# A change to a kernel

A Trainium2 kernel in Tile. Each change is traced through the code before it is run; then its result is given, and at the end why.

## The inputs

From the reference program:

~~~python
D_MODEL = 1024
BATCH = 1
SEQ = 1024
DEPTH = 2
EXPAND = 2
D_INNER = EXPAND * D_MODEL
N_HEADS = 8
HEAD_QK = D_MODEL // N_HEADS
HEAD_V = D_INNER // N_HEADS
QK_W = N_HEADS * HEAD_QK
CONV_K = 4
CHUNK = 64
NORM_EPS = 1e-6
N_MIXERS = 2
N_GDN = (DEPTH + 1) // 2
N_MLSTM = DEPTH // 2
GDN_IN = 2 * QK_W + 2 * D_INNER + 2 * N_HEADS
MLSTM_IN = 2 * QK_W + 3 * D_INNER + 2 * N_HEADS
kernel_name = 'hybrid_gdn_mlstm_interleaved'
_drawn_inputs = setup_inputs
def setup_inputs(seed: int = 0) -> dict:
    key = jax.random.key(seed)
    ks = jax.random.split(key, 16)
    nrm = jax.random.normal
    x = nrm(ks[0], (BATCH, SEQ, D_MODEL), jnp.float32)
    norm_w = 1.0 + 0.02 * nrm(ks[1], (DEPTH, D_MODEL), jnp.float32)
    final_norm_w = 1.0 + 0.02 * nrm(ks[2], (D_MODEL,), jnp.float32)
    gdn_w_in = nrm(ks[3], (N_GDN, D_MODEL, GDN_IN), jnp.float32) * D_MODEL ** -0.5
    gdn_conv_w = nrm(ks[4], (N_GDN, CONV_K, 2 * QK_W + D_INNER), jnp.float32) * CONV_K ** -0.5
    gdn_a_log = jnp.log(jax.random.uniform(ks[5], (N_GDN, N_HEADS), jnp.float32, 1.0, 16.0))
    dt = jnp.exp(jax.random.uniform(ks[6], (N_GDN, N_HEADS), jnp.float32, jnp.log(1e-3), jnp.log(1e-1)))
    gdn_dt_bias = dt + jnp.log(-jnp.expm1(-dt))
    gdn_norm_w = 1.0 + 0.02 * nrm(ks[7], (N_GDN, HEAD_V), jnp.float32)
    gdn_w_out = nrm(ks[8], (N_GDN, D_INNER, D_MODEL), jnp.float32) * D_INNER ** -0.5
    mlstm_w_in = nrm(ks[9], (N_MLSTM, D_MODEL, MLSTM_IN), jnp.float32) * D_MODEL ** -0.5
    mlstm_conv_w = nrm(ks[10], (N_MLSTM, CONV_K, 2 * QK_W), jnp.float32) * CONV_K ** -0.5
    mlstm_i_bias = 0.1 * nrm(ks[11], (N_MLSTM, N_HEADS), jnp.float32)
    mlstm_f_bias = jnp.linspace(3.0, 6.0, N_HEADS, dtype=jnp.float32)[None, :] + 0.1 * nrm(ks[12], (N_MLSTM, N_HEADS), jnp.float32)
    mlstm_norm_w = 1.0 + 0.02 * nrm(ks[13], (N_MLSTM, HEAD_V), jnp.float32)
    mlstm_w_out = nrm(ks[14], (N_MLSTM, D_INNER, D_MODEL), jnp.float32) * D_INNER ** -0.5
    return {'x': x, 'norm_w': norm_w, 'final_norm_w': final_norm_w,
            'gdn_w_in': gdn_w_in, 'gdn_conv_w': gdn_conv_w, 'gdn_a_log': gdn_a_log, 'gdn_dt_bias': gdn_dt_bias,
            'gdn_norm_w': gdn_norm_w, 'gdn_w_out': gdn_w_out,
            'mlstm_w_in': mlstm_w_in, 'mlstm_conv_w': mlstm_conv_w, 'mlstm_i_bias': mlstm_i_bias,
            'mlstm_f_bias': mlstm_f_bias, 'mlstm_norm_w': mlstm_norm_w, 'mlstm_w_out': mlstm_w_out}
def setup_inputs(seed=0):
    import zlib
    import numpy as np
    out = dict(_drawn_inputs(seed))
    spreads = {}
    factors = {'final_norm_w': 7.719, 'gdn_norm_w': 5.015, 'mlstm_i_bias': 64.0, 'mlstm_norm_w': 33.368}
    for name, (base, spread) in spreads.items():
        noise = np.random.default_rng([zlib.crc32(name.encode()), seed]).standard_normal(out[name].shape)
        drawn = base * np.exp(spread * noise) if base else spread * noise
        out[name] = __import__('jax').numpy.asarray(drawn.astype(out[name].dtype))
    for name, factor in factors.items():
        out[name] = (out[name] * factor).astype(out[name].dtype)
    return out
~~~

## The kernel

This version passes the check below.

~~~python
from contextlib import ExitStack
import concourse.bass as bass
import concourse.tile as tile
from concourse import mybir
from concourse.masks import make_identity
from concourse._compat import with_exitstack
F32 = mybir.dt.float32
F32R = mybir.dt.float32r
BF16 = mybir.dt.bfloat16
AF = mybir.ActivationFunctionType
ALU = mybir.AluOpType
AX = mybir.AxisListType
PSUM = bass.MemoryType.PSUM
P = 128
T = 1024
D = 1024
NT = T // P
KT = D // P
H = 8
DK = 128
DV = 256
ET = DV // P
QK = H * DK
DI = H * DV
EPS = 1e-6
NEG = -1e30
BLK = 32
NB = P // BLK
DIAG = BLK * P + BLK
HT = 4
TH = HT * P
@with_exitstack
def hybrid_kernel(ctx, tc, x_in, norm_w, final_norm_w, gdn_w_in, gdn_conv_w, gdn_a_log, gdn_dt_bias, gdn_norm_w,
                  gdn_w_out, mlstm_w_in, mlstm_conv_w, mlstm_i_bias, mlstm_f_bias, mlstm_norm_w, mlstm_w_out, out):
    nc = tc.nc
    mm = nc.tensor.matmul
    V, A, G = nc.vector, nc.scalar, nc.gpsimd
    const = ctx.enter_context(tc.tile_pool(name="const", bufs=1))
    big = ctx.enter_context(tc.tile_pool(name="big", bufs=1))
    wp = ctx.enter_context(tc.tile_pool(name="wp", bufs=2))
    hp = ctx.enter_context(tc.tile_pool(name="hp", bufs=2))
    sp = ctx.enter_context(tc.tile_pool(name="sp", bufs=2))
    dp = ctx.enter_context(tc.tile_pool(name="dp", bufs=1, space=bass.MemoryType.DRAM))
    pw = ctx.enter_context(tc.tile_pool(name="pw", bufs=8, space=PSUM))
    banks = {"p": 2, "b": 2, "c": 2, "d": 2}
    def pwork(name, tag="b"):
        return pw.tile([P, 512], F32, tag=tag, bufs=banks[tag], name=name)
    x = [big.tile([P, D], F32, name=f"x{c}") for c in range(NT)]
    for c in range(NT):
        nc.sync.dma_start(x[c], x_in[0, c * P:(c + 1) * P, :])
        if c == 0:
            nw0 = wp.tile([P, D], F32, tag="wraw", bufs=2, name="nw0")
            nc.sync.dma_start(nw0, norm_w[0].partition_broadcast(P))
    ident = const.tile([P, P], F32, name="ident")
    make_identity(nc, ident)
    ones = const.tile([P, P], F32, name="ones")
    G.memset(ones, 1.0)
    tri = sp.tile([P, P], F32, tag="sqr", bufs=1, name="tri")
    G.affine_select(tri, ones, pattern=[[1, P]], compare_op=ALU.is_ge, fill=0.0, base=0, channel_multiplier=-1)
    tail = sp.tile([P, P], F32, tag="xs", bufs=1, name="tail")
    G.affine_select(tail, ones, pattern=[[-1, P]], compare_op=ALU.is_gt, fill=0.0, base=0, channel_multiplier=1)
    cmask = const.tile([P, P], F32, name="cmask")
    G.memset(cmask, 0.0)
    G.affine_select(cmask, cmask, pattern=[[1, P]], compare_op=ALU.is_ge, fill=NEG, base=0, channel_multiplier=-1)
    def block_mask(name, blocks):
        m = const.tile([P, P], F32, name=name)
        G.memset(m, 0.0)
        for j0, j1, i0, i1 in blocks:
            G.memset(m[:, i0:i1], 1.0)
            for base, step in ((-j0, 1), (j1 - 1, -1)):
                G.affine_select(m[:, i0:i1], m[:, i0:i1], pattern=[[0, i1 - i0]], compare_op=ALU.is_ge, fill=0.0,
                                base=base, channel_multiplier=step)
        return m
    dmask = block_mask("dmask", [(b, b + BLK, b, b + BLK) for b in range(0, P, BLK)])
    lmask = {s: block_mask(f"lmask{s}", [(b, b + s, b + s, b + 2 * s) for b in range(0, P, 2 * s)]) for s in (32, 64)}
    mhalf = const.tile([P, 8], F32, name="mhalf")
    G.memset(mhalf, -0.5)
    phalf = const.tile([P, 8], F32, name="phalf")
    G.memset(phalf, 0.5)
    junk = const.tile([P, 512], BF16, name="junk")
    def columns(src_rows, n, name):
        rows = sp.tile([n, P], F32, tag="w", name=f"{name}_rows")
        nc.scalar.dma_start(rows, src_rows)
        ps = pwork(f"{name}_ps")
        nc.tensor.transpose(ps[:, :n], rows, ident[:n, :n])
        cols = const.tile([P, n], F32, name=name)
        V.tensor_copy(cols, ps[:, :n])
        return cols
    gcw = columns(gdn_conv_w[0].rearrange("t (c p) -> (t c) p", p=P), 4 * 32, "gcw")
    mcw = columns(mlstm_conv_w[0].rearrange("t (c p) -> (t c) p", p=P), 4 * 16, "mcw")
    gnw = columns(gdn_norm_w[0].rearrange("(e p) -> e p", p=P), ET, "gnw")
    mnw = columns(mlstm_norm_w[0].rearrange("(e p) -> e p", p=P), ET, "mnw")
    alog = const.tile([P, H], F32, name="alog")
    nc.scalar.dma_start(alog, gdn_a_log[0].partition_broadcast(P))
    dtb = const.tile([P, H], F32, name="dtb")
    nc.scalar.dma_start(dtb, gdn_dt_bias[0].partition_broadcast(P))
    ibias = const.tile([P, H], F32, name="ibias")
    nc.scalar.dma_start(ibias, mlstm_i_bias[0].partition_broadcast(P))
    fbias = const.tile([P, H], F32, name="fbias")
    nc.scalar.dma_start(fbias, mlstm_f_bias[0].partition_broadcast(P))
    h_hi = big.tile([P, KT, T], F32R, name="h_hi")
    h_lo = big.tile([P, KT, T], F32R, name="h_lo")
    def rstd_of(c, name):
        s2 = sp.tile([P, 2], F32, tag="s2", bufs=4, name=f"{name}_s2")
        ss = sp.tile([P, 1], F32, tag="ss", bufs=8, name=f"{name}_ss")
        for i in range(2):
            A.activation(junk, x[c][:, i * 512:(i + 1) * 512], AF.Square, accum_out=s2[:, i:i + 1])
        V.tensor_tensor(ss, s2[:, 0:1], s2[:, 1:2], ALU.add)
        V.tensor_scalar(ss, ss, 1.0 / D, EPS, ALU.mult, ALU.add)
        G.tensor_tensor(ss, ss, mhalf[:, :1], ALU.pow)
        return ss
    def load_row(src, name):
        t = wp.tile([P, D], F32, tag="wraw", bufs=2, name=name)
        nc.sync.dma_start(t, src.partition_broadcast(P))
        return t
    def prenorm(layer, nw):
        for c in range(NT):
            rstd = rstd_of(c, f"n{layer}_{c}")
            dst = slice(c * P, (c + 1) * P)
            for i in range(2):
                ps = pwork(f"hT{layer}_{c}_{i}", "p").rearrange("p (k t) -> p k t", k=4)
                hn = hp.tile([P, 512], F32, tag="acc", bufs=3, name=f"hn{layer}_{c}_{i}")
                s = slice(i * 512, (i + 1) * 512)
                V.scalar_tensor_tensor(hn, x[c][:, s], rstd, nw[:, s], ALU.mult, ALU.mult)
                for k in range(4):
                    nc.tensor.transpose(ps[:, k, :], hn[:, k * P:(k + 1) * P], ident)
                ks = slice(i * 4, i * 4 + 4)
                A.copy(h_hi[:, ks, dst], ps)
                V.tensor_tensor(h_lo[:, ks, dst], ps, h_hi.bitcast(F32)[:, ks, dst], ALU.subtract)
    def load_w(src, shape, name):
        raw = wp.tile(shape, F32, tag="wraw", bufs=2, name=f"{name}_raw")
        nc.sync.dma_start(raw, src)
        return raw
    def split(raw, name):
        shape = list(raw.shape)
        hi = wp.tile(shape, F32R, tag="ws_hi", bufs=3, name=f"{name}_hi")
        lo = wp.tile(shape, F32R, tag="ws_lo", bufs=3, name=f"{name}_lo")
        A.copy(hi, raw)
        V.tensor_tensor(lo, raw, hi.bitcast(F32), ALU.subtract)
        return hi, lo
    def proj_t(w, c0, n, name):
        shape = [P, KT, n]
        raw = load_w(w[:, c0:c0 + n].rearrange("(k p) n -> p k n", p=P), shape, name)
        parts = [split(raw[:, kh * 4:kh * 4 + 4, :], f"{name}_{kh}") for kh in range(2)]
        res = []
        for half in range(2):
            ps = pwork(f"{name}_ps{half}", "p")
            ts = slice(half * TH, (half + 1) * TH)
            for k in range(KT):
                hi, lo = parts[k // 4]
                for i, (w_, h_) in enumerate(((hi, h_hi), (hi, h_lo), (lo, h_hi))):
                    mm(ps[:n, :], w_[:, k % 4, :], h_[:, k, ts], start=k == 0 and i == 0, stop=k == KT - 1 and i == 2)
            res.append(ps)
        return res
    def conv_silu(pss, cw, ntile, tl, dsts, name):
        col = lambda tap: cw[:, tap * ntile + tl:tap * ntile + tl + 1]
        last = None
        for half, (ps, dst) in enumerate(zip(pss, dsts)):
            A.activation(dst, ps, AF.Copy, scale=col(3))
            if half == 0:
                last = sp.tile([P, 3], F32, tag="last", bufs=3, name=f"{name}_last")
                V.tensor_copy(last, ps[:, TH - 3:])
            for d in (1, 2, 3):
                V.scalar_tensor_tensor(dst[:, d:], ps[:, :TH - d], col(3 - d), dst[:, d:], ALU.mult, ALU.add)
                if half:
                    V.scalar_tensor_tensor(dst[:, :d], last[:, 3 - d:], col(3 - d), dst[:, :d], ALU.mult, ALU.add)
            A.activation(dst, dst, AF.Silu)
    def conv_qk(w, cw, ntile, h, st, name):
        for nm, c0, tl in (("k", QK + h * DK, H + h), ("q", h * DK, h)):
            ps = proj_t(w, c0, P, f"{name}{nm}{h}")
            st[nm] = [hp.tile([P, TH], F32, tag=nm, bufs=3, name=f"{name}{nm}T{h}_{half}") for half in range(2)]
            conv_silu(ps, cw, ntile, tl, st[nm], f"{name}{nm}{h}")
    def load_wout(w, h, nw, name):
        res = []
        for e in range(ET):
            r0 = h * DV + e * P
            raw = load_w(w[r0:r0 + P, :], [P, D], f"{name}_{e}")
            hi = wp.tile([P, D], F32R, tag=f"wo_hi{e}", bufs=1, name=f"{name}_hi{e}")
            lo = wp.tile([P, D], F32R, tag=f"wo_lo{e}", bufs=1, name=f"{name}_lo{e}")
            A.activation(hi, raw, AF.Copy, scale=nw[:, e:e + 1])
            V.scalar_tensor_tensor(lo, raw, nw[:, e:e + 1], hi.bitcast(F32), ALU.mult, ALU.subtract)
            res.append((hi, lo))
        return res
    def gate_and_out(o_ps, r, gate, wo, c, name):
        g = sp.tile([P, DV], F32, tag="g", name=f"{name}_g")
        A.activation(g, o_ps[:, :DV], AF.Copy, scale=r)
        gp = pwork(f"{name}_gp", "d")
        for e in range(ET):
            nc.tensor.transpose(gp[:, e * P:(e + 1) * P], g[:, e * P:(e + 1) * P], ident)
        g3 = g.rearrange("p (e t) -> p e t", e=ET)
        V.tensor_tensor(g3, gp[:, :DV].rearrange("p (e t) -> p e t", e=ET), gate[:, :, c * P:(c + 1) * P], ALU.mult)
        ghi = sp.tile([P, ET, P], F32R, tag="ghi", name=f"{name}_ghi")
        glo = sp.tile([P, ET, P], F32R, tag="glo", name=f"{name}_glo")
        A.copy(ghi, g3)
        V.tensor_tensor(glo, g3, ghi.bitcast(F32), ALU.subtract)
        for s in range(0, D, 512):
            ps = pwork(f"{name}_out{s}", "d")
            n = 0
            for e in range(ET):
                hi, lo = wo[e]
                for a, b in ((ghi, hi), (ghi, lo), (glo, hi)):
                    mm(ps, a[:, e, :], b[:, s:s + 512], start=n == 0, stop=n == 3 * ET - 1)
                    n += 1
            V.tensor_tensor(x[c][:, s:s + 512], x[c][:, s:s + 512], ps, ALU.add)
    def rms_factor(o_ps, extra, name):
        r = sp.tile([P, 1], F32, tag="r", bufs=4, name=f"{name}_r")
        A.activation(junk[:, :DV], o_ps[:, :DV], AF.Square, accum_out=r)
        V.scalar_tensor_tensor(r, r, 1.0 / DV, extra, ALU.mult, ALU.add)
        G.tensor_tensor(r, r, mhalf[:, :1], ALU.pow)
        return r
    def log1p_exp_neg_abs(t, name):
        mk = lambda s: sp.tile([P, H * NT], F32, tag=f"lp_{s}", bufs=1, name=f"{name}_{s}")
        z, s, s2, p = mk("z"), mk("s"), mk("s2"), mk("p")
        V.scalar_tensor_tensor(z, t, -1.0, t, ALU.mult, ALU.max)
        A.activation(z, z, AF.Exp, scale=-1.0)
        V.tensor_scalar(s, z, 2.0, None, ALU.add)
        V.reciprocal(s, s)
        V.tensor_tensor(s, s, z, ALU.mult)
        V.tensor_tensor(s2, s, s, ALU.mult)
        V.tensor_scalar(p, s2, 1.0 / 17, None, ALU.mult)
        for n in (15, 13, 11, 9, 7, 5, 3):
            V.scalar_tensor_tensor(p, p, 1.0 / n, s2, ALU.add, ALU.mult)
        V.scalar_tensor_tensor(p, p, 1.0, s, ALU.add, ALU.mult)
        V.tensor_scalar(p, p, 2.0, None, ALU.mult)
        return p
    hc = lambda t: t.rearrange("p (h c) -> p h c", c=NT)
    prenorm(0, nw0)
    GA = 2 * QK + 2 * DI
    def gate_columns(w, c0, name):
        n = 2 * H
        raw = load_w(w[:, c0:c0 + n].rearrange("(k p) n -> p k n", p=P), [P, KT, n], name)
        wg = sp.tile([P, KT, 2 * n], F32R, tag="wg", bufs=1, name=f"{name}_w")
        A.copy(wg[:, :, :n], raw)
        V.tensor_tensor(wg[:, :, n:], raw, wg.bitcast(F32)[:, :, :n], ALU.subtract)
        gt_ps = pwork(f"{name}_t")
        for half in range(2):
            ps = pwork(f"{name}_ps{half}", "p")
            for k in range(KT):
                for i, h_ in enumerate((h_hi, h_lo)):
                    mm(ps[:2 * n, :], wg[:, k, :], h_[:, k, half * TH:(half + 1) * TH], start=k == 0 and i == 0,
                       stop=k == KT - 1 and i == 1)
            row = hp.tile([2 * n, TH], F32, tag="acc", bufs=3, name=f"{name}_row{half}")
            A.copy(row, ps[:2 * n, :])
            for c in range(HT):
                c_ = (half * HT + c) * 2 * n
                nc.tensor.transpose(gt_ps[:, c_:c_ + 2 * n], row[:, c * P:(c + 1) * P], ident[:2 * n, :2 * n])
        parts = gt_ps[:, :NT * 2 * n].rearrange("p (c n) -> p n c", c=NT)
        res = sp.tile([P, n, NT], F32, tag="gcols", bufs=1, name=f"{name}_c")
        V.tensor_copy(res, parts[:, :n, :])
        V.tensor_tensor(res, res, parts[:, n:, :], ALU.add)
        return res
    NG = H * NT
    gt = gate_columns(gdn_w_in[0], GA, "ggate")
    gk = lambda name: const.tile([P, H * NT], F32, name=name)
    a_t, beta = gk("a_t"), gk("beta")
    V.tensor_tensor(hc(a_t), gt[:, :H, :], dtb.unsqueeze(2).to_broadcast([P, H, NT]), ALU.add)
    A.activation(hc(beta), gt[:, H:, :], AF.Exp, scale=-1.0)
    V.tensor_scalar(beta, beta, 1.0, None, ALU.add)
    V.reciprocal(beta, beta)
    lp = log1p_exp_neg_abs(a_t, "sp")
    V.scalar_tensor_tensor(a_t, a_t, 0.0, lp, ALU.max, ALU.add)
    A.activation(alog, alog, AF.Exp)
    V.scalar_tensor_tensor(hc(a_t), hc(a_t), -1.0, alog.unsqueeze(2).to_broadcast([P, H, NT]), ALU.mult, ALU.mult)
    gcs, nlam, ekd, dec = gk("gcs"), gk("nlam"), gk("ekd"), gk("dec")
    cum = pwork("cum")
    mm(cum[:, :NG], tri, a_t, start=True, stop=True)
    mm(cum[:, NG:2 * NG], tail, a_t, start=True, stop=True)
    mm(cum[:, 2 * NG:3 * NG], ones, a_t, start=True, stop=True)
    V.tensor_copy(gcs, cum[:, :NG])
    A.activation(nlam, cum[:, :NG], AF.Exp)
    V.tensor_scalar(nlam, nlam, -1.0, None, ALU.mult)
    A.activation(ekd, cum[:, NG:2 * NG], AF.Exp)
    A.activation(dec, cum[:, 2 * NG:3 * NG], AF.Exp)
    gr_ps = pwork("gr_ps")
    nc.tensor.transpose(gr_ps[:NG, :P], gcs, ident)
    gr_sb = sp.tile([NG, P], F32, tag="rr", bufs=1, name="gr_sb")
    V.tensor_copy(gr_sb, gr_ps[:NG, :P])
    g_dram = dp.tile([H, T], F32, name="g_dram")
    nc.sync.dma_start(g_dram.rearrange("h (c t) -> (h c) t", t=P), gr_sb)
    def to_tokens(t, v, e, name):
        vp = pwork(name)
        for c in range(HT):
            nc.tensor.transpose(vp[:, c * P:(c + 1) * P], t[:, c * P:(c + 1) * P], ident)
        A.copy(v[:, :, e * P:(e + 1) * P], vp.rearrange("p (c d) -> p c d", c=HT))
    def gdn_v(h, st):
        st["v"] = [hp.tile([P, HT, DV], F32, tag="v", bufs=2, name=f"gv{h}_h{half}") for half in range(2)]
        for e in range(ET):
            ps = proj_t(gdn_w_in[0], 2 * QK + h * DV + e * P, P, f"gv{h}_{e}")
            t = [hp.tile([P, TH], F32, tag="acc", bufs=3, name=f"gvT{h}_{e}_{half}") for half in range(2)]
            conv_silu(ps, gcw, 32, 2 * H + 2 * h + e, t, f"gv{h}_{e}")
            for half in range(2):
                to_tokens(t[half], st["v"][half], e, f"gvp{h}_{e}_{half}")
        for half, v in enumerate(st["v"]):
            V.tensor_tensor(v, v, st["irk"][:, half * HT:half * HT + HT].unsqueeze(2).to_broadcast([P, HT, DV]),
                            ALU.mult)
    def gdn_z(h, st):
        st["gate"] = hp.tile([P, ET, T], F32, tag="gate", bufs=1, name=f"gz{h}")
        for e in range(ET):
            ps = proj_t(gdn_w_in[0], 2 * QK + DI + h * DV + e * P, P, f"gzp{h}_{e}")
            for half in range(2):
                A.activation(st["gate"][:, e, half * TH:(half + 1) * TH], ps[half], AF.Silu)
    def gdn_prepare(h, st):
        sk = sp.tile([P, NT], F32, tag="sk", name=f"sk{h}")
        sq = sp.tile([P, NT], F32, tag="sq", name=f"sq{h}")
        b = sp.tile([P, NT], F32, tag="b", name=f"b{h}")
        irk = sp.tile([P, NT], F32, tag="irk", name=f"irk{h}")
        eq = sp.tile([P, NT], F32, tag="eq", name=f"eq{h}")
        nb = sp.tile([P, NT], F32, tag="nb", name=f"nb{h}")
        st.update(b=b, eq=eq, irk=irk, kd=[], at=[], nt=[], tt=[])
        nd = sp.tile([NB * NT, BLK, BLK], F32, tag="nd", bufs=1, name=f"nd{h}")
        for half in range(2):
            q, k = st["q"][half], st["k"][half]
            g0 = h * NT + half * HT
            hs, gs = slice(half * HT, half * HT + HT), slice(g0, g0 + HT)
            for nm, t, s in (("k", k, sk), ("q", q, sq)):
                tp = pwork(f"tp{nm}{h}_{half}")
                for c in range(HT):
                    nc.tensor.transpose(tp[:, c * P:(c + 1) * P], t[:, c * P:(c + 1) * P], ident)
                junk = sp.tile([P, TH], F32, tag="sqr", bufs=1, name=f"sqr{nm}{h}_{half}")
                A.activation(junk, tp, AF.Square)
                V.tensor_reduce(s[:, hs], junk.rearrange("p (c d) -> p c d", c=HT), AX.X, ALU.add)
                if nm == "k":
                    kd = hp.tile([P, HT, P], F32, tag="kd", bufs=2, name=f"kd{h}_{half}")
                    V.tensor_tensor(kd, tp.rearrange("p (c d) -> p c d", c=HT),
                                    ekd[:, gs].unsqueeze(2).to_broadcast([P, HT, P]), ALU.mult)
                    st["kd"].append(kd)
            V.tensor_scalar(sk[:, hs], sk[:, hs], EPS, None, ALU.add)
            V.reciprocal(b[:, hs], sk[:, hs])
            V.tensor_tensor(b[:, hs], b[:, hs], beta[:, gs], ALU.mult)
            V.tensor_scalar(nb[:, hs], b[:, hs], -1.0, None, ALU.mult)
            G.tensor_tensor(irk[:, hs], sk[:, hs], phalf[:, :HT], ALU.pow)
            V.tensor_scalar(eq[:, hs], sq[:, hs], 1e-6, EPS * DK, ALU.add, ALU.mult)
            grow_b = hp.tile([P, TH], F32, tag="rowb", bufs=1, name=f"growb{h}_{half}")
            nc.sync.dma_start(grow_b, g_dram[h, half * TH:(half + 1) * TH].partition_broadcast(P))
            at = hp.tile([P, HT, P], F32, tag="at", bufs=3, name=f"at{h}_{half}")
            nt = hp.tile([P, HT, P], F32, tag="nt", bufs=2, name=f"nt{h}_{half}")
            for c in range(HT):
                V.scalar_tensor_tensor(at[:, c, :], grow_b[:, c * P:(c + 1) * P], gcs[:, g0 + c:g0 + c + 1],
                                       cmask, ALU.subtract, ALU.min)
            A.activation(at, at, AF.Exp)
            for c2 in range(0, HT, 2):
                gq = pwork(f"gq{h}_{half}_{c2}").rearrange("p (c n i) -> p c n i", c=2, n=2)
                for c in range(2):
                    s_ = slice((c2 + c) * P, (c2 + c + 1) * P)
                    mm(gq[:, c, 0, :], k[:, s_], k[:, s_], start=True, stop=True)
                    mm(gq[:, c, 1, :], k[:, s_], q[:, s_], start=True, stop=True)
                for c in range(2):
                    cc = c2 + c
                    V.scalar_tensor_tensor(nt[:, cc, :], gq[:, c, 0, :], nb[:, half * HT + cc:half * HT + cc + 1],
                                           at[:, cc, :], ALU.mult, ALU.mult)
                V.tensor_tensor(at[:, c2:c2 + 2, :], gq[:, :, 1, :], at[:, c2:c2 + 2, :], ALU.mult)
            st["at"].append(at)
            st["nt"].append(nt)
            nt_dram = dp.tile([HT, NB * DIAG], F32, tag="nt", bufs=2, name=f"nt_dram{h}_{half}")
            nc.sync.dma_start(nt_dram[:, :P * P].rearrange("c (p i) -> p c i", i=P), nt)
            diag = nt_dram.rearrange("c (b r) -> c b r", r=DIAG)[:, :, :BLK * P]
            diag = diag.rearrange("c b (j i) -> c b j i", i=P)[:, :, :, :BLK]
            for c in range(HT):
                p0 = (half * HT + c) * NB
                nc.sync.dma_start(nd[p0:p0 + NB], diag[c])
            A.activation(grow_b, grow_b, AF.Exp)
            V.tensor_tensor(q, q, grow_b, ALU.mult)
        for j in range(1, BLK - 1):
            n = BLK - 1 - j
            pr = sp.tile([NB * NT, BLK * BLK // 4], F32, tag="pr", bufs=1, name=f"pr{h}_{j}")
            pr = pr[:, :j * n].rearrange("p (c r) -> p c r", c=j)
            G.tensor_tensor(pr, nd[:, :j, j:j + 1].to_broadcast([NB * NT, j, n]),
                            nd[:, j:j + 1, j + 1:].to_broadcast([NB * NT, j, n]), ALU.mult)
            G.tensor_tensor(nd[:, :j, j + 1:], nd[:, :j, j + 1:], pr, ALU.add)
        G.memset(nd.rearrange("p c r -> p (c r)")[:, ::BLK + 1], 1.0)
        st["tb"] = dp.tile([2, HT, P, BLK], F32, tag="tb", bufs=2, name=f"tb_dram{h}")
        nc.sync.dma_start(st["tb"].rearrange("h c (b j) i -> (h c b) (j i)", j=BLK), nd.rearrange("p c r -> p (c r)"))
    def gdn_merge(h, st):
        for half in range(2):
            nt = st["nt"][half]
            td = sp.tile([P, HT, BLK], F32, tag="td", bufs=1, name=f"td{h}_{half}")
            nc.sync.dma_start(td, st["tb"][half].rearrange("c p i -> p c i"))
            tt = hp.tile([P, HT, P], F32, tag="tt", bufs=2, name=f"tt{h}_{half}")
            V.tensor_tensor(tt.rearrange("p c (b i) -> p c b i", i=BLK),
                            td.unsqueeze(2).to_broadcast([P, HT, NB, BLK]),
                            dmask.rearrange("p (b i) -> p b i", i=BLK).unsqueeze(1).to_broadcast([P, HT, NB, BLK]),
                            ALU.mult)
            t_ = sp.tile([P, HT, P], F32, tag="t", bufs=1, name=f"t{h}_{half}")
            V.transpose(t_, tt)
            def minus_m_t(s):
                mt = sp.tile([P, HT, P], F32, tag="sqr", bufs=1, name=f"mt{h}_{half}_{s}")
                V.tensor_tensor(mt, nt, lmask[s].unsqueeze(1).to_broadcast([P, HT, P]), ALU.mult)
                xp = pwork(f"xp{h}_{half}_{s}").rearrange("p (c i) -> p c i", c=HT)
                for c in range(HT):
                    mm(xp[:, c, :], mt[:, c, :], t_[:, c, :], start=True, stop=True)
                return xp
            xp = minus_m_t(32)
            xs = sp.tile([P, HT, P], F32, tag="xs", bufs=1, name=f"xs{h}_{half}")
            A.copy(xs, xp)
            yp = pwork(f"yp{h}_{half}").rearrange("p (c i) -> p c i", c=HT)
            yt = pwork(f"yt{h}_{half}").rearrange("p (c i) -> p c i", c=HT)
            for c in range(HT):
                mm(yp[:, c, :], tt[:, c, :], xs[:, c, :], start=True, stop=True)
            for c in range(HT):
                mm(yt[:, c, :], xs[:, c, :], tt[:, c, :], start=True, stop=True)
            V.tensor_tensor(t_, t_, yp, ALU.add)
            V.tensor_tensor(tt, tt, yt, ALU.add)
            xp = minus_m_t(64)
            xs = sp.tile([P, HT, 64], F32, tag="xs", bufs=1, name=f"xl{h}_{half}")
            A.copy(xs, xp[:, :, :64])
            yt = pwork(f"yl{h}_{half}").rearrange("p (c i) -> p c i", c=HT)
            for c in range(HT):
                mm(yt[:64, c, :64], xs[:, c, :], tt[:, c, 64:], start=True, stop=True)
            A.copy(tt[:64, :, 64:], yt[:64, :, :64])
            st["tt"].append(tt)
    def gdn_scan(h, st, wo):
        S = None
        for c in range(NT):
            half, cc = divmod(c, HT)
            q, k = st["q"][half], st["k"][half]
            s_ = slice(cc * P, (cc + 1) * P)
            col = lambda t: t[:, h * NT + c:h * NT + c + 1]
            v = st["v"][half][:, cc, :]
            if S is None:
                rr = v
            else:
                ks = pwork(f"ks{h}_{c}", "c")
                mm(ks[:, :DV], k[:, s_], S, start=True, stop=True)
                rr = sp.tile([P, DV], F32, tag="rr", bufs=1, name=f"rr{h}_{c}")
                V.scalar_tensor_tensor(rr, ks[:, :DV], col(nlam), v, ALU.mult, ALU.add)
            yp = pwork(f"y{h}_{c}", "c")
            mm(yp[:, :DV], st["tt"][half][:, cc, :], rr, start=True, stop=True)
            w = sp.tile([P, DV], F32, tag="w", name=f"w{h}_{c}")
            A.activation(w, yp[:, :DV], AF.Copy, scale=st["b"][:, c:c + 1])
            Sn = None
            if c < NT - 1:
                spn = pwork(f"sn{h}_{c}", "c")
                mm(spn[:, :DV], st["kd"][half][:, cc, :], w, start=True, stop=True)
                Sn = sp.tile([P, DV + 1], F32, tag="S", name=f"S{h}_{c}")[:, :DV]
                if S is None:
                    V.tensor_copy(Sn, spn[:, :DV])
                else:
                    V.scalar_tensor_tensor(Sn, S, col(dec), spn[:, :DV], ALU.mult, ALU.add)
            op = pwork(f"o{h}_{c}", "c")
            if S is not None:
                mm(op[:, :DV], q[:, s_], S, start=True, stop=False)
            mm(op[:, :DV], st["at"][half][:, cc, :], w, start=S is None, stop=True)
            S = Sn
            r = rms_factor(op, st["eq"][:, c:c + 1], f"g{h}_{c}")
            gate_and_out(op, r, st["gate"], wo, c, f"go{h}_{c}")
    def gdn_head(h):
        st = {}
        conv_qk(gdn_w_in[0], gcw, 32, h, st, "g")
        gdn_prepare(h, st)
        gdn_v(h, st)
        gdn_merge(h, st)
        gdn_z(h, st)
        return st
    st = gdn_head(0)
    for h in range(H):
        wo = load_wout(gdn_w_out[0], h, gnw, f"gwo{h}")
        gdn_scan(h, st, wo)
        if h < H - 1:
            st = gdn_head(h + 1)
    prenorm(1, load_row(norm_w[1], "nw1"))
    MG = 2 * QK + 3 * DI
    w1 = mlstm_w_in[0]
    mt_ = gate_columns(w1, MG, "mgate")
    ig, lf = gk("ig"), gk("lf")
    V.tensor_tensor(hc(ig), mt_[:, :H, :], ibias.unsqueeze(2).to_broadcast([P, H, NT]), ALU.add)
    V.tensor_tensor(hc(lf), mt_[:, H:, :], fbias.unsqueeze(2).to_broadcast([P, H, NT]), ALU.add)
    lp = log1p_exp_neg_abs(lf, "ls")
    V.scalar_tensor_tensor(lf, lf, 0.0, lp, ALU.min, ALU.subtract)
    rp = pwork("rp")
    nc.tensor.transpose(rp[:NG, :P], ig, ident)
    nc.tensor.transpose(rp[:NG, P:2 * P], lf, ident)
    igr, lfr, b_r, m_r, mx = (sp.tile([NG, P], F32, tag=t, bufs=n, name=f"row{i}") for i, (t, n) in
                              enumerate((("w", 2), ("w", 2), ("g", 2), ("g", 2), ("rr", 1))))
    V.tensor_copy(igr, rp[:NG, :P])
    V.tensor_copy(lfr, rp[:NG, P:2 * P])
    V.tensor_tensor_scan(b_r, ones[:NG, :], lfr, 0.0, ALU.mult, ALU.add)
    V.tensor_tensor_scan(m_r, lfr, igr, NEG, ALU.add, ALU.max)
    ep = pwork("ep")
    nc.tensor.transpose(ep[:1, :NG], b_r[:, P - 1:P], ident[:NG, :NG])
    nc.tensor.transpose(ep[:1, NG:2 * NG], m_r[:, P - 1:P], ident[:NG, :NG])
    er = hp.tile([1, 2 * NG], F32, tag="acc", bufs=3, name="er")
    V.tensor_copy(er, ep[:1, :2 * NG])
    me = sp.tile([1, NG], F32, tag="me", bufs=1, name="me")
    G.memset(me, 0.0)
    for h in range(H):
        o = h * NT
        V.tensor_tensor_scan(me[:, o + 1:o + NT], er[:, o:o + NT - 1], er[:, NG + o:NG + o + NT - 1], 0.0, ALU.add,
                             ALU.max)
    mc = pwork("mc")
    nc.tensor.transpose(mc[:NG, :1], me, ident[:1, :1])
    mp = sp.tile([NG, 1], F32, tag="mp", bufs=1, name="mp")
    V.tensor_copy(mp, mc[:NG, :1])
    V.scalar_tensor_tensor(m_r, b_r, mp, m_r, ALU.add, ALU.max)
    V.tensor_tensor(igr, igr, b_r, ALU.subtract)
    V.tensor_tensor(b_r, b_r, m_r, ALU.subtract)
    A.activation(lfr, b_r, AF.Exp, bias=mp)
    A.activation(mx, igr, AF.Exp, bias=b_r[:, P - 1:P])
    A.activation(m_r, m_r, AF.Exp, scale=-1.0)
    m_dram = dp.tile([2, NG, P], F32, name="m_dram")
    nc.sync.dma_start(m_dram[0], b_r)
    nc.sync.dma_start(m_dram[1], lfr)
    mrow = m_dram.rearrange("n (h c) t -> n h (c t)", c=NT)
    alpha, wkey, em = gk("alpha"), gk("wkey"), gk("em")
    for src, dst, scale in ((igr, alpha, 1.0), (mx, wkey, DK ** -0.5), (m_r, em, 1.0)):
        tp = pwork(f"cols_{dst.name}")
        nc.tensor.transpose(tp[:, :NG], src, ident[:NG, :NG])
        V.tensor_scalar(dst, tp[:, :NG], scale, None, ALU.mult)
    def mlstm_project(h):
        st = {"v": []}
        conv_qk(w1, mcw, 16, h, st, "m")
        for half in range(2):
            va = hp.tile([P, HT, DV + 1], F32, tag="v", bufs=2, name=f"mv{h}_h{half}")
            G.memset(va[:, :, DV:DV + 1], 1.0)
            st["v"].append(va)
        for e in range(ET):
            ps = proj_t(w1, 2 * QK + h * DV + e * P, P, f"mv{h}_{e}")
            for half in range(2):
                t = hp.tile([P, TH], F32, tag="acc", bufs=3, name=f"mvT{h}_{e}_{half}")
                A.copy(t, ps[half])
                to_tokens(t, st["v"][half], e, f"mvp{h}_{e}_{half}")
        return st
    def mlstm_gate(h, st):
        gate = hp.tile([P, ET, T], F32, tag="gate", bufs=1, name=f"mg{h}")
        st["gate"] = gate
        for e in range(ET):
            ps = proj_t(w1, 2 * QK + DI + h * DV + e * P, P, f"mog{h}_{e}")
            for half in range(2):
                A.activation(gate[:, e, half * TH:(half + 1) * TH], ps[half], AF.Sigmoid)
            ps = proj_t(w1, 2 * QK + 2 * DI + h * DV + e * P, P, f"mz{h}_{e}")
            for half in range(2):
                hs = slice(half * TH, (half + 1) * TH)
                sz = hp.tile([P, TH], F32, tag="acc", bufs=3, name=f"msz{h}_{e}_{half}")
                A.activation(sz, ps[half], AF.Silu)
                V.tensor_tensor(gate[:, e, hs], gate[:, e, hs], sz, ALU.mult)
    def mlstm_prepare(h, st):
        st.update(kd=[], at=[], int=[])
        for half in range(2):
            q, k = st["q"][half], st["k"][half]
            hs = slice(half * TH, (half + 1) * TH)
            g0 = h * NT + half * HT
            rho_b = hp.tile([P, TH], F32, tag="rowb", bufs=1, name=f"rhob{h}_{half}")
            nc.sync.dma_start(rho_b, mrow[0, h, hs].partition_broadcast(P))
            int_b = hp.tile([P, TH], F32, tag="tt", bufs=2, name=f"intb{h}_{half}")
            nc.sync.dma_start(int_b, mrow[1, h, hs].partition_broadcast(P))
            tp = pwork(f"mtp{h}_{half}")
            for c in range(HT):
                nc.tensor.transpose(tp[:, c * P:(c + 1) * P], k[:, c * P:(c + 1) * P], ident)
            kd = hp.tile([P, HT, P], F32, tag="kd", bufs=2, name=f"mkd{h}_{half}")
            V.tensor_tensor(kd, tp.rearrange("p (c d) -> p c d", c=HT),
                            wkey[:, g0:g0 + HT].unsqueeze(2).to_broadcast([P, HT, P]), ALU.mult)
            at = hp.tile([P, HT, P], F32, tag="at", bufs=3, name=f"mat{h}_{half}")
            for c in range(HT):
                V.scalar_tensor_tensor(at[:, c, :], rho_b[:, c * P:(c + 1) * P], alpha[:, g0 + c:g0 + c + 1], cmask,
                                       ALU.add, ALU.min)
            A.activation(at, at, AF.Exp)
            gp_ = pwork(f"mg{h}_{half}").rearrange("p (c i) -> p c i", c=HT)
            for c in range(HT):
                s_ = slice(c * P, (c + 1) * P)
                mm(gp_[:, c, :], k[:, s_], q[:, s_], start=True, stop=True)
            V.scalar_tensor_tensor(at, gp_, DK ** -0.5, at, ALU.mult, ALU.mult)
            V.tensor_tensor(q, q, int_b, ALU.mult)
            st["kd"].append(kd)
            st["at"].append(at)
            st["int"].append(int_b)
    def mlstm_scan(h, st, wo):
        S = None
        for c in range(NT):
            half, cc = divmod(c, HT)
            q = st["q"][half]
            s_ = slice(cc * P, (cc + 1) * P)
            va = st["v"][half][:, cc, :]
            op = pwork(f"mo{h}_{c}", "c")
            if S is not None:
                mm(op[:, :DV + 1], q[:, s_], S, start=True, stop=False)
            mm(op[:, :DV + 1], st["at"][half][:, cc, :], va, start=S is None, stop=True)
            if c < NT - 1:
                spn = pwork(f"msn{h}_{c}", "c")
                mm(spn[:, :DV + 1], st["kd"][half][:, cc, :], va, start=True, stop=True)
                Sn = sp.tile([P, DV + 1], F32, tag="S", name=f"mS{h}_{c}")
                if S is None:
                    V.tensor_copy(Sn, spn[:, :DV + 1])
                else:
                    last = (cc + 1) * P
                    V.scalar_tensor_tensor(Sn, S, st["int"][half][:, last - 1:last], spn[:, :DV + 1], ALU.mult, ALU.add)
                S = Sn
            den = sp.tile([P, 1], F32, tag="den", bufs=4, name=f"den{h}_{c}")
            nq = sp.tile([P, 1], F32, tag="nq", bufs=4, name=f"nq{h}_{c}")
            V.tensor_copy(nq, op[:, DV:DV + 1])
            V.scalar_tensor_tensor(den, nq, -1.0, nq, ALU.mult, ALU.max)
            V.tensor_tensor(den, den, em[:, h * NT + c:h * NT + c + 1], ALU.max)
            V.scalar_tensor_tensor(den, den, EPS, den, ALU.mult, ALU.mult)
            r = rms_factor(op, den, f"m{h}_{c}")
            gate_and_out(op, r, st["gate"], wo, c, f"mo{h}_{c}")
    st = mlstm_project(0)
    mlstm_prepare(0, st)
    for h in range(H):
        mlstm_gate(h, st)
        wo = load_wout(mlstm_w_out[0], h, mnw, f"mwo{h}")
        mlstm_scan(h, st, wo)
        if h < H - 1:
            st = mlstm_project(h + 1)
            mlstm_prepare(h + 1, st)
    fw = load_row(final_norm_w, "fw")
    for c in range(NT):
        rstd = rstd_of(c, f"f{c}")
        V.scalar_tensor_tensor(x[c], x[c], rstd, fw, ALU.mult, ALU.mult)
        nc.sync.dma_start(out[0, c * P:(c + 1) * P, :], x[c])
_INS = ['x', 'norm_w', 'final_norm_w', 'gdn_w_in', 'gdn_conv_w', 'gdn_a_log', 'gdn_dt_bias', 'gdn_norm_w', 'gdn_w_out',
        'mlstm_w_in', 'mlstm_conv_w', 'mlstm_i_bias', 'mlstm_f_bias', 'mlstm_norm_w', 'mlstm_w_out']
_OUTS = [((1, T, D), 'float32')]
def kernel(**inputs):
    import numpy as _np
    import concourse.bacc as _bacc
    from concourse.bass_utils import run_bass_kernel_spmd as _run
    nc = _bacc.Bacc("TRN2", target_bir_lowering=False, num_devices=1, dynamic_dma_scratch_size=1024)
    arrays, args = {}, []
    for name in _INS:
        a = _np.ascontiguousarray(inputs[name])
        arrays[f"in_{name}_dram"] = a
        args.append(nc.dram_tensor(f"in_{name}_dram", a.shape, mybir.dt.from_np(a.dtype), kind="ExternalInput").ap())
    for i, (shape, dtype) in enumerate(_OUTS):
        dt = mybir.dt.from_np(_np.dtype(dtype))
        args.append(nc.dram_tensor(f"out_{i}_dram", shape, dt, kind="ExternalOutput").ap())
    with tile.TileContext(nc, schedule_with_timeline_sim=True) as tc:
        hybrid_kernel(tc, *args)
    r = _run(nc, [arrays], core_ids=[0])
    return r.results[0]["out_0_dram"]
~~~

## The check

Each version is built for the chip and then run in the instruction-level simulator with its race detector on. The run must end, and the outputs must be finite and agree with the reference within bounds. A version can fail by a data race, a semaphore race, a deadlock, NaN or inf, wrong values, a read of memory that it has not written, or a refusal by the build. The simulator fills memory that was never written with NaN and refuses most reads of bytes that still belong to an earlier tile. Tile gives a tile its slot at its first write; tiles of one tag take their slots in the order in which the code first writes them, while other ready work may be reordered; a deadlock over slots is found when the kernel is built. The race detector takes semaphore waits and drains, with what follows from them, as order. Queue order serves between TensorE's matmuls and transposes, except in the row-tile case below; on another engine it does not order a compute instruction's write after an earlier compute instruction's read, whatever the distance. It also counts as data races, when nothing orders them, two engines on one PSUM bank and 32-partition quadrant, reads included; two matmuls from different row tiles of one tiling mode into one bank and quadrant; and two Pool instructions in which different Q7 cores both read or both write the same 16 partitions, the cores being counted from each operand's start partition. A wait on an engine's compute instruction covers its earlier compute instructions. Most reads of SBUF or PSUM bytes last written under another tensor's name are refused, padding included.

## Change 1, to the kernel above

~~~diff
--- before.py
+++ after.py
@@ -78,6 +78,7 @@
     phalf = const.tile([P, 8], F32, name="phalf")
     G.memset(phalf, 0.5)
     junk = const.tile([P, 512], BF16, name="junk")
+    junk_o = const.tile([P, DV], BF16, name="junk_o")
     def columns(src_rows, n, name):
         rows = sp.tile([n, P], F32, tag="w", name=f"{name}_rows")
         nc.scalar.dma_start(rows, src_rows)
@@ -136,7 +137,7 @@
         hi = wp.tile(shape, F32R, tag="ws_hi", bufs=3, name=f"{name}_hi")
         lo = wp.tile(shape, F32R, tag="ws_lo", bufs=3, name=f"{name}_lo")
         A.copy(hi, raw)
-        V.tensor_tensor(lo, raw, hi.bitcast(F32), ALU.subtract)
+        G.tensor_tensor(lo, raw, hi.bitcast(F32), ALU.subtract)
         return hi, lo
     def proj_t(w, c0, n, name):
         shape = [P, KT, n]
@@ -188,7 +189,7 @@
         for e in range(ET):
             nc.tensor.transpose(gp[:, e * P:(e + 1) * P], g[:, e * P:(e + 1) * P], ident)
         g3 = g.rearrange("p (e t) -> p e t", e=ET)
-        V.tensor_tensor(g3, gp[:, :DV].rearrange("p (e t) -> p e t", e=ET), gate[:, :, c * P:(c + 1) * P], ALU.mult)
+        V.tensor_tensor(g3, gp[:, :DV].rearrange("p (e t) -> p e t", e=ET), gate[c // HT][:, :, c % HT * P:(c % HT + 1) * P], ALU.mult)
         ghi = sp.tile([P, ET, P], F32R, tag="ghi", name=f"{name}_ghi")
         glo = sp.tile([P, ET, P], F32R, tag="glo", name=f"{name}_glo")
         A.copy(ghi, g3)
@@ -204,13 +205,12 @@
             V.tensor_tensor(x[c][:, s:s + 512], x[c][:, s:s + 512], ps, ALU.add)
     def rms_factor(o_ps, extra, name):
         r = sp.tile([P, 1], F32, tag="r", bufs=4, name=f"{name}_r")
-        A.activation(junk[:, :DV], o_ps[:, :DV], AF.Square, accum_out=r)
+        A.activation(junk_o, o_ps[:, :DV], AF.Square, accum_out=r)
         V.scalar_tensor_tensor(r, r, 1.0 / DV, extra, ALU.mult, ALU.add)
         G.tensor_tensor(r, r, mhalf[:, :1], ALU.pow)
         return r
     def log1p_exp_neg_abs(t, name):
-        mk = lambda s: sp.tile([P, H * NT], F32, tag=f"lp_{s}", bufs=1, name=f"{name}_{s}")
-        z, s, s2, p = mk("z"), mk("s"), mk("s2"), mk("p")
+        z, s, s2, p = (sp.tile([P, H * NT], F32, tag=t, bufs=1, name=f"{name}_{t}") for t in ("t", "xs", "sqr", "pr"))
         V.scalar_tensor_tensor(z, t, -1.0, t, ALU.mult, ALU.max)
         A.activation(z, z, AF.Exp, scale=-1.0)
         V.tensor_scalar(s, z, 2.0, None, ALU.add)
@@ -229,7 +229,7 @@
     def gate_columns(w, c0, name):
         n = 2 * H
         raw = load_w(w[:, c0:c0 + n].rearrange("(k p) n -> p k n", p=P), [P, KT, n], name)
-        wg = sp.tile([P, KT, 2 * n], F32R, tag="wg", bufs=1, name=f"{name}_w")
+        wg = sp.tile([P, KT, 2 * n], F32R, tag="nd", bufs=1, name=f"{name}_w")
         A.copy(wg[:, :, :n], raw)
         V.tensor_tensor(wg[:, :, n:], raw, wg.bitcast(F32)[:, :, :n], ALU.subtract)
         gt_ps = pwork(f"{name}_t")
@@ -245,7 +245,7 @@
                 c_ = (half * HT + c) * 2 * n
                 nc.tensor.transpose(gt_ps[:, c_:c_ + 2 * n], row[:, c * P:(c + 1) * P], ident[:2 * n, :2 * n])
         parts = gt_ps[:, :NT * 2 * n].rearrange("p (c n) -> p n c", c=NT)
-        res = sp.tile([P, n, NT], F32, tag="gcols", bufs=1, name=f"{name}_c")
+        res = sp.tile([P, n, NT], F32, tag="td", bufs=1, name=f"{name}_c")
         V.tensor_copy(res, parts[:, :n, :])
         V.tensor_tensor(res, res, parts[:, n:, :], ALU.add)
         return res
@@ -294,11 +294,11 @@
             V.tensor_tensor(v, v, st["irk"][:, half * HT:half * HT + HT].unsqueeze(2).to_broadcast([P, HT, DV]),
                             ALU.mult)
     def gdn_z(h, st):
-        st["gate"] = hp.tile([P, ET, T], F32, tag="gate", bufs=1, name=f"gz{h}")
+        st["gate"] = [hp.tile([P, ET, TH], F32, tag="gate", bufs=3, name=f"gz{h}_{half}") for half in range(2)]
         for e in range(ET):
             ps = proj_t(gdn_w_in[0], 2 * QK + DI + h * DV + e * P, P, f"gzp{h}_{e}")
             for half in range(2):
-                A.activation(st["gate"][:, e, half * TH:(half + 1) * TH], ps[half], AF.Silu)
+                A.activation(st["gate"][half][:, e, :], ps[half], AF.Silu)
     def gdn_prepare(h, st):
         sk = sp.tile([P, NT], F32, tag="sk", name=f"sk{h}")
         sq = sp.tile([P, NT], F32, tag="sq", name=f"sq{h}")
@@ -359,7 +359,7 @@
                 p0 = (half * HT + c) * NB
                 nc.sync.dma_start(nd[p0:p0 + NB], diag[c])
             A.activation(grow_b, grow_b, AF.Exp)
-            V.tensor_tensor(q, q, grow_b, ALU.mult)
+            G.tensor_tensor(q, q, grow_b, ALU.mult)
         for j in range(1, BLK - 1):
             n = BLK - 1 - j
             pr = sp.tile([NB * NT, BLK * BLK // 4], F32, tag="pr", bufs=1, name=f"pr{h}_{j}")
@@ -520,18 +520,16 @@
                 to_tokens(t, st["v"][half], e, f"mvp{h}_{e}_{half}")
         return st
     def mlstm_gate(h, st):
-        gate = hp.tile([P, ET, T], F32, tag="gate", bufs=1, name=f"mg{h}")
-        st["gate"] = gate
+        st["gate"] = gate = [hp.tile([P, ET, TH], F32, tag="gate", bufs=3, name=f"mg{h}_{half}") for half in range(2)]
         for e in range(ET):
             ps = proj_t(w1, 2 * QK + DI + h * DV + e * P, P, f"mog{h}_{e}")
             for half in range(2):
-                A.activation(gate[:, e, half * TH:(half + 1) * TH], ps[half], AF.Sigmoid)
+                A.activation(gate[half][:, e, :], ps[half], AF.Sigmoid)
             ps = proj_t(w1, 2 * QK + 2 * DI + h * DV + e * P, P, f"mz{h}_{e}")
             for half in range(2):
-                hs = slice(half * TH, (half + 1) * TH)
                 sz = hp.tile([P, TH], F32, tag="acc", bufs=3, name=f"msz{h}_{e}_{half}")
                 A.activation(sz, ps[half], AF.Silu)
-                V.tensor_tensor(gate[:, e, hs], gate[:, e, hs], sz, ALU.mult)
+                V.tensor_tensor(gate[half][:, e, :], gate[half][:, e, :], sz, ALU.mult)
     def mlstm_prepare(h, st):
         st.update(kd=[], at=[], int=[])
         for half in range(2):
~~~

### Trace

1. The diff, in order:
 - New const tile `junk_o` [P, 256] BF16.
 - `split`: `lo` subtraction moves from Vector to Pool, tags `wraw`, `ws_hi`, `ws_lo`.
 - `gate_and_out`: the gate is indexed `gate[c // HT]`, columns `c % HT * P`.
 - `rms_factor`: the discarded output goes to `junk_o`.
 - `log1p_exp_neg_abs`: tiles z, s, s2, p move from four private tags to `t`, `xs`, `sqr`, `pr`, each bufs=1.
 - `gate_columns`: `wg` moves to tag `nd`, `res` to tag `td`, both bufs=1.
 - `gdn_z` and `mlstm_gate`: gate becomes two [P, ET, TH] tiles, tag `gate`, bufs=3.
 - `gdn_prepare`: `q *= grow_b` moves to Pool.

2. `junk_o` is written by `A.activation(junk_o, o_ps[:, :DV], AF.Square, accum_out=r)` and never read. Its shape [P, 256] equals that of the input. ScalarE reads PSUM and writes SBUF, which is legal. Closed.

3. Is `G.tensor_tensor(lo, raw, hi.bitcast(F32), ...)` legal on Pool? `raw` is an SBUF slice of a `wraw` tile, `hi` and `lo` are SBUF tiles, and no operand is in PSUM. The Trainium skill (GPSIMD Engine Reference) says PSUM is out of Pool's reach and that elementwise work runs slower there. The producer of `hi` is ScalarE and the reader of `lo` is TensorE, both cross-engine dependencies that Tile tracks. The same holds for `G.tensor_tensor(q, q, grow_b, ALU.mult)`: both operands are SBUF [P, 512], and each core touches only its own 16 partitions. Its later reader is `mm(..., q[:, s_], S)`. The earlier reads by `mm(gq[:, c, 1, :], k, q)` precede it in code and are tracked. Closed.

4. Gate indexing. For c=0: tile 0, columns 0:128. For c=3: tile 0, columns 384:512. For c=4: tile 1, columns 0:128. For c=7: tile 1, columns 384:512. The writes `gate[half][:, e, :]` cover 512 columns for e=0 and 1, so every read column is written first. The slots with bufs=3: head 0 takes two, head 1's half 0 takes the third, and head 1's half 1 needs head 0's half 0, whose last reader is `gdn_scan(0)` at c=3, earlier in code and independent of head 1. No cycle there. `mlstm_gate` follows the same pattern.

5. Space, since growth could matter. The gate goes from 8192 to 12288 (+4096) and `junk_o` adds 512. Removed are the `lp_*` tags 1024, `wg` 1024 and `gcols` 512. Net growth is +2048 bytes. Full sum per partition, with small tiles rounded to 32 bytes:
 - const: masks, ident and ones 3072; mhalf/phalf 64; junk 1024; junk_o 512; gcw, mcw, gnw, mnw 832; four biases 128; eleven `gk` tiles 2816. Total 8448.
 - big: 3 × 32768 = 98304.
 - wp: 8192 + 6144 + 6144 + 16384 = 36864.
 - hp: acc, k, q, at 24576; v 8224; gate 12288; kd, nt, tt 12288; rowb 2048. Total 59424.
 - sp: sqr, xs, w 6144; s2, ss, last 480; g, ghi, glo 6144; r 128; six small column tags 384; nd 4096; pr 1024; td 512; t 2048; rr 1024; S 2112; me, mp, den, nq 544. Total 24640.
 The sum is 227680. The limit is 229376 less the scratch of 1024 given in `kernel` and small reserves, that is about 228200. It fits with about 500 bytes left, so no refusal for space follows.

6. Names in `log1p_exp_neg_abs`: the generator's `for t in (...)` has its own scope, so the argument `t` still names `a_t` or `lf` in the following lines. Each 256-byte tile fits tags `t` 2048, `xs` 2048, `sqr` 2048, `pr` 1024. No shape fault.

7. Who holds those four slots at the first call, `lp = log1p_exp_neg_abs(a_t, "sp")`? Tags `t` and `pr` have no earlier user. Tag `sqr` with bufs=1 has one: `tri = sp.tile([P, P], F32, tag="sqr", bufs=1, name="tri")`. Tag `xs` with bufs=1 has one: `tail = sp.tile([P, P], F32, tag="xs", bufs=1, name="tail")`. Both are first written at the start by `G.affine_select`. Are they dead by the call? Their readers are `mm(cum[:, :NG], tri, a_t, ...)` and `mm(cum[:, NG:2 * NG], tail, a_t, ...)`, which stand after the call in the code.

8. Follow the first write of s, `V.tensor_scalar(s, z, 2.0, None, ALU.add)`. It needs the single `xs` slot, so it waits for the release of `tail`. That release depends on all accessors of `tail`, the second cum matmul included. That matmul reads `a_t` after `V.scalar_tensor_tensor(a_t, a_t, 0.0, lp, ALU.max, ALU.add)` and after the multiplication by `alog`. The former reads `lp`, which is p, and p is computed from `s2` and `s`. So s waits for tail's release, which waits for the cum matmul, which waits for a_t, then lp, then s. This is a closed cycle.

9. Can the scheduler escape by reordering? The cum matmul cannot precede the writes of `a_t` it reads, and s has only one possible slot. The same cycle exists a second time: s2 in `sqr` waits for `tri`, whose reader `mm(cum[:, :NG], tri, a_t)` needs `a_t`, hence s2. In the previous version the tiles had tags of their own, and `tri` and `tail` were released by the matmuls before `sqr` and `xs` were reused in `gdn_prepare` and `gdn_merge`.

10. The remaining tag moves. `wg` in `nd`: its last readers are the gate matmuls, finished before head 0's `nd` is needed. `res` in `td`: read by the `a_t` and `beta` lines, whose first reads precede `log1p` and do not depend on it, so it frees before `gdn_merge`. In the second call for `lf`, the users of `t`, `xs`, `sqr`, `pr` belong to gdn head 7 and do not depend on `lf`. These close.

11. Weighing: space fits, the Pool moves are legal, and the gate indexing is right. The one fault is the slot cycle of steps 7 to 9, present on every schedule and met when slots are assigned, before any simulated value exists. The forecast is a deadlock over tags `xs` and `sqr`, found when the kernel is built.

Verdict before the run: it deadlocks (chance of passing: 2 in 100).

### Result

The version deadlocked.

~~~text
DeadlockException: Deadlock detected!
Tile sp_xs_438 (needed by I-443, InstTensorScalarPtr from kernel.py::216) is waiting for a slot of tag 'xs' of pool 'sp' (bufs=1); all of that tag's slots are held by tail_102.
Tile gvT0_1_1_999 (needed by I-1007, InstActivation from kernel.py::160) is waiting for a slot of tag 'acc' of pool 'hp' (bufs=3); all of that tag's slots are held by gvT0_0_0_909, gvT0_0_1_910, gvT0_1_0_998.
Tile gzp1_0_raw_2238 (needed by I-2239, InstDMACopy from kernel.py::133) is waiting for a slot of tag 'wraw' of pool 'wp' (bufs=2); all of that tag's slots are held by gv1_0_raw_1972, gv1_1_raw_2061.
Tile gq1_ps0_1689 (needed by I-1690, InstMatmult from kernel.py::153) is waiting for a slot of tag 'p' of pool 'pw' (bufs=2); all of that tag's slots are held by gk1_ps1_1637, gv0_1_ps1_973.
Tile gkT1_1_1663 (needed by I-1671, InstActivation from kernel.py::160) is waiting for a slot of tag 'k' of pool 'hp' (bufs=3); all of that tag's slots are held by gkT0_0_539, gkT0_1_540, gkT1_0_1662.
Tile gv1_0_1_hi_1978 (needed by I-1980, InstTensorCopy from kernel.py::139) is waiting for a slot of tag 'ws_hi' of pool 'wp' (bufs=3); all of that tag's slots are held by gq1_0_hi_1681, gq1_1_hi_1685, gv1_0_0_hi_1974.
If the tiles on a line above must be live at the same time, raise bufs= for their tag or give some of them another tag.
  line 622, in kernel: with tile.TileContext(nc, schedule_with_timeline_sim=True) as tc:
~~~

## Trying a fix

Steps 7 to 9 found this: `sp_xs_438` is `s`, whose first write I-443 waits on tag `xs` (bufs=1), held by `tail_102`. Tag `sqr` closes the same cycle for `s2` through `tri`. Both need slots whose earlier users never depend on `lp`; `nd` and `td` offer them.

~~~diff
--- before.py
+++ after.py
@@ -211,5 +211,5 @@
         return r
     def log1p_exp_neg_abs(t, name):
-        z, s, s2, p = (sp.tile([P, H * NT], F32, tag=t, bufs=1, name=f"{name}_{t}") for t in ("t", "xs", "sqr", "pr"))
+        z, s, s2, p = (sp.tile([P, H * NT], F32, tag=t, bufs=1, name=f"{name}_{t}") for t in ("t", "nd", "td", "pr"))
         V.scalar_tensor_tensor(z, t, -1.0, t, ALU.mult, ALU.max)
         A.activation(z, z, AF.Exp, scale=-1.0)
~~~

`s` follows `wg` in `nd`, whose last readers are the gate matmuls; `s2` follows `res` in `td`, last read before the call. Neither depends on `lp`, and the second call repeats this order. The 256-byte tiles fit slots of 4096 and 512 bytes, so the total of 227680 stays. The new waits all point backwards. What remains is a fault the deadlock hid, in the Pool moves or the `gate` slots; both traced clean. Chance of passing: 88 in 100.

The patched version passed the check.

The run confirms the cure: the build finds no slot cycle and the values hold; the patched version was not run on a chip. With the new tags `s` waits for `wg` and `s2` for `res`, and the first `nd` and `td` tiles of the heads wait for `s` and `s2` in turn; two of the four scratch moves change tag. Moving `tri` and `tail` out of `sqr` and `xs` would break the cycle too, but two private tags would need 1024 bytes where about 480 remain. The forecast's "total of 227680" repeats a sum of the trace; the padded total is 227712. No run tested either tag move alone.

## Why change 1 failed

A slot passes to the next tile of its tag only after its holder's last access. The statement of the check says that a tile takes its slot at its first write, and the message shows `tail_102` still holding the only `xs` slot when `s` needs it. The earlier kernel already kept `tri` and `tail` in `sqr` and `xs`; what protected it were the private `lp_*` tags, which no mask ever held.

On a chip. The build stops while the instructions are being ordered, so no program exists and nothing reaches a chip.

The trace in hindsight. The forecast was right. Steps 7 and 8 decided it, and the message prints the pair that they name.

Step 5 has a false number. "v 8224" leaves out padding: 257 × 4 × 4 = 4112 bytes pads to 4128, so two slots take 8256. The hp total is then 59456, the full sum 227712, and about 480 bytes remain. The finding that it fits stands.

The `sqr` ring of step 9 is real in the code but not in the message; the patched version lacks it, since `s2` moved too. That version also keeps the three gate slots, the Pool moves and the `nd` and `td` reuse by `wg` and `res`, so its pass settles those doubts together for the check.

To carry over. When scratch tiles are moved to a bufs=1 tag, list every earlier tile of that tag and its accesses. If one of them depends on a value computed through the new tile, the slot can never be released. With more slots the same happens when every slot is held in this way.
